# A change to a kernel

A Trainium2 kernel in Tile for eight cores. Each change is traced through the code before it is run; then its result is given, and at the end why.

## The inputs

From the reference program:

~~~python
D_MODEL = 1024
BATCH = 1
SEQ = 1024
DEPTH = 2
CHUNK = 64
Q_BLOCK = 128
HEAD_DIM = 64
H_SB = 6
H_SW = 6
H_SW_KV = 2
SW_GROUP = H_SW // H_SW_KV
WINDOW = 128
W_CHUNKS = WINDOW // CHUNK
H_DIFF = 4
DIFF_QK_DIM = HEAD_DIM // 2
DIFF_V_DIM = HEAD_DIM
SB_W = H_SB * HEAD_DIM
SW_Q_W = H_SW * HEAD_DIM
SW_KV_W = H_SW_KV * HEAD_DIM
DF_QK_W = H_DIFF * 2 * DIFF_QK_DIM
DF_V_W = H_DIFF * DIFF_V_DIM
IN_WIDTHS = (SB_W, SB_W, SB_W, SW_Q_W, SW_KV_W, SW_KV_W, DF_QK_W, DF_QK_W, DF_V_W)
IN_WIDTH = SB_W * 3 + SW_Q_W + 2 * SW_KV_W + 2 * DF_QK_W + DF_V_W
MIX_WIDTH = SB_W + SW_Q_W + DF_V_W
D_FF = 4 * D_MODEL
NUM_BUCKETS = 32
MAX_DISTANCE = 128
N_BIAS_HEADS = H_SW + H_DIFF
EPS = 1e-6
NEG = -1e30
kernel_name = 'hybrid_stickbreak_swa_sink_diffattn_block'
_drawn_inputs = setup_float32
def setup_float32(seed: int = 0) -> dict:
    key = jax.random.key(0)
    ks = jax.random.split(key, 12)
    f32 = jnp.float32
    x = jax.random.normal(ks[0], (BATCH, SEQ, D_MODEL), f32)
    rel_bias = 0.5 * jax.random.normal(ks[1], (NUM_BUCKETS, N_BIAS_HEADS), f32)
    norm1_g = 1.0 + 0.02 * jax.random.normal(ks[2], (DEPTH, D_MODEL), f32)
    w_in = jax.random.normal(ks[3], (DEPTH, D_MODEL, IN_WIDTH), f32) * D_MODEL ** -0.5
    sw_sink = 0.5 * jax.random.normal(ks[4], (DEPTH, H_SW), f32)
    diff_lambda = 0.1 * jax.random.normal(ks[5], (DEPTH, 4, DIFF_QK_DIM), f32)
    diff_norm_g = 1.0 + 0.02 * jax.random.normal(ks[6], (DEPTH, DIFF_V_DIM), f32)
    w_out = jax.random.normal(ks[7], (DEPTH, MIX_WIDTH, D_MODEL), f32) * MIX_WIDTH ** -0.5
    norm2_g = 1.0 + 0.02 * jax.random.normal(ks[8], (DEPTH, D_MODEL), f32)
    w_up = jax.random.normal(ks[9], (DEPTH, D_MODEL, D_FF), f32) * D_MODEL ** -0.5
    w_down = jax.random.normal(ks[10], (DEPTH, D_FF, D_MODEL), f32) * D_FF ** -0.5
    final_g = 1.0 + 0.02 * jax.random.normal(ks[11], (D_MODEL,), f32)
    return {'x': x, 'rel_bias': rel_bias, 'norm1_g': norm1_g, 'w_in': w_in, 'sw_sink': sw_sink,
            'diff_lambda': diff_lambda, 'diff_norm_g': diff_norm_g, 'w_out': w_out,
            'norm2_g': norm2_g, 'w_up': w_up, 'w_down': w_down, 'final_g': final_g}
def setup_float32(seed=0):
    import zlib
    import numpy as np
    out = dict(_drawn_inputs(seed))
    spreads = {}
    factors = {'norm1_g': 2.804, 'sw_sink': 64.0, 'diff_norm_g': 6.01, 'final_g': 7.99, 'norm2_g': 2.7}
    for name, (base, spread) in spreads.items():
        noise = np.random.default_rng([zlib.crc32(name.encode()), seed]).standard_normal(out[name].shape)
        drawn = base * np.exp(spread * noise) if base else spread * noise
        out[name] = __import__('jax').numpy.asarray(drawn.astype(out[name].dtype))
    for name, factor in factors.items():
        out[name] = (out[name] * factor).astype(out[name].dtype)
    return out
def setup_inputs():
    return {k: jnp.asarray(v).astype(jnp.bfloat16) for k, v in setup_float32(0).items()}
~~~

## The kernel

This version passes the check below.

~~~python
import math
import ml_dtypes
import numpy as np
import concourse.bass as bass
from concourse import mybir
F32 = mybir.dt.float32
BF = mybir.dt.bfloat16
HF = mybir.dt.float16
AF = mybir.ActivationFunctionType
OP = mybir.AluOpType
AX = mybir.AxisListType
GROUPS = [list(range(8))]
EPS = 1e-6
NEG = -1e30
DEPTH = 2
TX0 = 1040
TXL = 1320
BUCKETS = [(-1100, -91, 15), (-90, -64, 14), (-63, -46, 13), (-45, -32, 12), (-31, -23, 11), (-22, -16, 10),
           (-15, -12, 9), (-11, -8, 8), (-7, -7, 7), (-6, -6, 6), (-5, -5, 5), (-4, -4, 4), (-3, -3, 3),
           (-2, -2, 2), (-1, -1, 1), (0, 0, 0), (1, 1, 17), (2, 2, 18), (3, 3, 19), (4, 4, 20), (5, 5, 21),
           (6, 6, 22), (7, 7, 23), (8, 11, 24), (12, 15, 25), (16, 22, 26), (23, 31, 27), (32, 45, 28),
           (46, 63, 29), (64, 90, 30), (91, 1099, 31)]
ALL = ("core_a", "core_b", "hbm")
def input_shard_spec():
    return {"w_up": (None, None, ALL), "w_down": (None, ALL, None)}
def _consts():
    bf = ml_dtypes.bfloat16
    p = np.arange(128)
    key = 8 * (p % 16) + p // 16
    cols = {}
    def put(name, a):
        full = np.zeros((128, a.shape[1]), np.float32)
        full[: a.shape[0]] = a
        cols[name] = full
    put("ident", np.eye(128))
    put("tri", -(key[:, None] >= key[None, :]).astype(np.float32))
    put("negones", -np.ones((128, 128)))
    put("ones_d", np.full((128, 128), 2.0 ** -10))
    put("blk64", (p[:, None] // 64 == p[None, :] // 64) / 64.0)
    put("permD", (p[:, None] == (32 * (p // 32) + 31 - p % 32)[None, :]).astype(np.float32))
    cc, hd, i = p // 64, (p % 64) // 8, p % 8
    a = np.zeros((48, 128), np.float32)
    sk = np.zeros((6, 128), np.float32)
    for m in range(128):
        if hd[m] < 6:
            a[hd[m] * 8 + 7 - i[m], m] = 1
            sk[hd[m], m] = 1
    put("A", a)
    put("A0", a * (cc == 0))
    put("A1", a * (cc > 0))
    put("S", sk)
    m64 = np.zeros((128, 64), np.float32)
    for m in range(128):
        m64[m, (m // 64) * 32 + m % 32] = 1
    put("M64", m64)
    pa = np.zeros((128, 128), np.float32)
    pb = np.zeros((128, 128), np.float32)
    for m in range(128):
        r, j = m // 16, m % 16
        if j < 8:
            pa[r * 16 + j + 8, m] = 1
        else:
            pb[r * 16 + j - 8, m] = 1
    put("PA", pa)
    put("PB", pb)
    dm = np.zeros((128, 256), np.float32)
    for m in range(128):
        c = (31 - m % 32) // 8
        for kb in range(2):
            kk = kb * 128 + key
            dm[m, kb * 128:(kb + 1) * 128] = np.where(kk // 64 <= c, 0.0, NEG)
    put("dmask", dm)
    mcol = (p // 32) % 2
    put("coef", np.stack([1.0 - mcol, -1.0 * mcol], 1))
    off, blob, n = {}, [], 0
    for k, v in cols.items():
        off[k] = (n, v.shape[1])
        n += v.shape[1]
        blob.append(v)
    blob = np.concatenate(blob, 1).astype(bf)
    e = np.zeros((32, TXL + 8), np.float32)
    rel = np.arange(TXL + 8) - TX0
    for lo, hi, b in BUCKETS:
        e[b] = (rel >= lo) & (rel <= hi)
    mk = np.zeros((8, 128, 384), np.float32)
    R, j = p // 16, p % 16
    for rank in range(8):
        jq = np.arange(16)
        v = np.where((j[:, None] < jq[None, :]) | ((j[:, None] == jq[None, :]) & (R[:, None] < rank)), 0.0, NEG)
        lo, hi = np.full((128, 32), 0.0), np.full((128, 32), NEG)
        lo[:, :16] = v
        hi[:, 16:] = v
        z32 = np.zeros((128, 32))
        mk[rank] = np.concatenate([lo, z32, lo, z32, hi, z32, hi, z32, lo, lo, hi, hi], 1)
    return off, blob, e.astype(bf), mk.astype(bf)
def bc(ap, shape):
    return ap.broadcast_to(shape)
def kernel(tc, ins, outs):
    nc = tc.nc
    out = outs[0]
    x = ins["x"]
    off, blob_np, e_np, mk_np = _consts()
    blob_d = nc.inline_tensor(blob_np, name="cblob")
    e_d = nc.inline_tensor(e_np, name="conehot")
    mk_d = nc.inline_tensor(mk_np, name="cmask")
    tdram = nc.dram_tensor("tbias", (10, TXL), BF)
    from contextlib import ExitStack
    with ExitStack() as es:
        cp = es.enter_context(tc.sbuf_pool(name="cp", bufs=1))
        wk = es.enter_context(tc.sbuf_pool(name="wk", bufs=1))
        ps = es.enter_context(tc.psum_pool(name="ps", bufs=1))
        nosync = mybir.DependencyInfo(mybir.DependencyClass.NoSync, mybir.DependencyReason.DATA)
        pe = {}
        def mm(o, l, r, start, stop=True, after=None):
            ins_ = nc.tensor.matmul(o, l, r, start=start, stop=stop, skip_group_check=True)
            if after is not None:
                tc.add_manual_dep(ins_.ins, after.ins.name, nosync, reason="psum group order")
            if pe.get("pin") is not None:
                tc.add_manual_dep(ins_.ins, pe["pin"].ins.name, nosync, reason="issue order")
                pe["pin"] = None
            pe["last"] = ins_
            return ins_
        def W(shape, dt, tag, bufs=1):
            return wk.tile(shape, dt, name=tag, tag=tag, bufs=bufs)
        def pm(dt=F32):
            return ps.tile([128, 512 if dt == F32 else 1024], dt, name="pm", tag="a", bufs=5)
        def pp():
            return ps.tile([128, 512], F32, name="pp", tag="p", bufs=2)
        zero = cp.tile([128, 128], BF, name="zero")
        nc.gpsimd.memset(zero[:], 0.0)
        def po_bank():
            t = ps.tile([128, 512], F32, name="po", tag="o", bufs=1)
            return t, mm(t[:], zero[:], blob[:, 0:512], True)
        nc.scalar.preload_act_table_set("natural_log_exp_and_others")
        epst = cp.tile([128, 1], F32, name="epst")
        nc.vector.memset(epst[:], EPS)
        qZ, qS = [], []
        for h in range(2):
            z_ = cp.tile([128, 3, 2, 64], HF, name=f"qZ{h}")
            s_ = cp.tile([128, 8, 2, 24], HF, name=f"qS{h}")
            nc.gpsimd.memset(z_[:], 0.0)
            nc.gpsimd.memset(s_[:], 0.0)
            qZ.append(z_)
            qS.append(s_)
        pid = nc.sync.partition_id()
        xr = W([128, 1024], BF, "ru", 2)
        nc.sync.dma_start(out=xr[:], in_=x[0].rearrange("(l r) d -> r l d", r=8)[bass.ds(pid, 1)].squeeze(0))
        blob = cp.tile([128, blob_np.shape[1]], BF, name="blob")
        nc.scalar.dma_start(out=blob[:], in_=blob_d[:, :])
        def C(name, rows=128):
            o, n = off[name]
            return blob[0:rows, o:o + n]
        eoh = W([32, TXL // 2], BF, "ee", 3)
        eoh2 = W([32, TXL // 2], BF, "ee", 3)
        relb = cp.tile([32, 10], BF, name="relb")
        def load_tables():
            nc.sync.dma_start(out=relb[:], in_=ins["rel_bias"][:, :])
            nc.sync.dma_start(out=eoh[:], in_=e_d[:, bass.ds(7 - pid, TXL // 2)])
            nc.sync.dma_start(out=eoh2[:], in_=e_d[:, bass.ds(7 + TXL // 2 - pid, TXL // 2)])
        def win_cols(l, t, cols, after=None, ev=None):
            src = ins["w_in"][l].rearrange("(k p) n -> p k n", p=128)
            first = None
            for a, b in cols:
                if ev is not None:
                    nc.vector.tensor_copy(t[0:1, 0, a:a + 1], ev)
                if after is not None and first is None:
                    nc.sync.dma_start(out=t[0:1, 0, a:a + 1], in_=after)
                d_ = nc.sync.dma_start(out=t[:, :, a:b], in_=src[:, :, a:b])
                if after is not None and first is not None:
                    tc.add_manual_dep(d_.ins, first.ins.name, nosync, reason="dma queue order")
                first = first or d_
        KCOLS = ((384, 768), (1536, 1664), (2048, 2304))
        QCOLS = ((0, 384), (1152, 1536), (1792, 2048))
        VCOLS = ((768, 1152), (1664, 1792), (2304, 2560))
        def load_win(l, after=None):
            t = cp.tile([128, 8, 2560], BF, name="win", tag="win", bufs=1)
            if after is None:
                win_cols(l, t, KCOLS)
                load_tables()
                win_cols(l, t, QCOLS)
            else:
                win_cols(l, t, KCOLS + QCOLS + VCOLS, after)
            return t
        gsrc = cp.tile([40, 128], BF, name="gsrc")
        for n_, nm in enumerate(("norm1_g", "norm2_g")):
            nc.scalar.dma_start(out=gsrc[n_ * 16:(n_ + 1) * 16, :],
                                in_=ins[nm][:, :].rearrange("l (d p) -> (l d) p", p=128))
        nc.scalar.dma_start(out=gsrc[32:40, :], in_=ins["final_g"][:].rearrange("(d p) -> d p", p=128))
        win = [load_win(0)]
        mask = cp.tile([128, 384], BF, name="mask")
        nc.sync.dma_start(out=mask[:], in_=mk_d[bass.ds(pid, 1), :, :].squeeze(0))
        snk = cp.tile([6, 2], BF, name="snk")
        nc.sync.dma_start(out=snk[:], in_=ins["sw_sink"][:, :].rearrange("l h -> h l"))
        lamt = cp.tile([128, 256], BF, name="lamt")
        nc.sync.dma_start(out=lamt[:], in_=ins["diff_lambda"][:, :, :].rearrange("l a d -> (l a d)").partition_broadcast(128))
        dg = cp.tile([128, 2], BF, name="dg")
        for hh in range(2):
            nc.sync.dma_start(out=dg[64 * hh:64 * hh + 64, :], in_=ins["diff_norm_g"][:, :].rearrange("l d -> d l"))
        wup, wdn, wout = [], [], []
        def gate(t, src):
            nc.sync.dma_start(out=t, in_=src)
        def hold(t, src, dve=False):
            if dve:
                nc.vector.tensor_copy(t, src)
            else:
                nc.scalar.copy(t, src)
        def load_wout(l, ev0, ev1, dve=False):
            wo = cp.tile([128, 8, 1024], BF, name="wout", tag="wout", bufs=1)
            src = ins["w_out"][l]
            hold(wo[0:1, 0, 0:1], ev0, dve)
            nc.sync.dma_start(out=wo[:, 0:3, :], in_=src[0:384].rearrange("(k p) n -> p k n", p=128))
            for r0 in (0, 64):
                hold(wo[r0:r0 + 1, 3, 0:1], ev1, dve)
            hold(wo[0:1, 6, 0:1], ev1, dve)
            for kv in range(2):
                nc.sync.dma_start(out=wo[64 * kv:64 * kv + 64, 3:6, :],
                                  in_=src[384 + 192 * kv:384 + 192 * kv + 192].rearrange("(k p) n -> p k n", p=64))
            nc.sync.dma_start(out=wo[:, 6:8, :], in_=src[768:1024].rearrange("(k p) n -> p k n", p=128))
            wout.append(wo)
        def load_up(l, ev):
            wu = cp.tile([128, 8, 512], BF, name="wup", tag="wup", bufs=1)
            hold(wu[0:1, 0, 0:1], ev)
            nc.sync.dma_start(out=wu[:], in_=ins["w_up"][l].rearrange("(k p) n -> p k n", p=128))
            wup.append(wu)
        def load_dn(l, ev=None, after=None):
            wd = cp.tile([128, 4, 1024], BF, name="wdn", tag="wdn", bufs=2)
            if ev is not None:
                hold(wd[0:1, 0, 0:1], ev)
            else:
                nc.sync.dma_start(out=wd[0:1, 0, 0:1], in_=after)
            nc.sync.dma_start(out=wd[:], in_=ins["w_down"][l].rearrange("(k p) n -> p k n", p=128))
            wdn.append(wd)
        identh = cp.tile([128, 128], HF, name="identh")
        nc.vector.tensor_copy(identh[:], C("ident"))
        gT = cp.tile([128, 40], F32, name="gT")
        pg = pm(BF)
        nc.tensor.transpose(pg[:, 0:40], gsrc[:], C("ident", 40)[:, 0:40])
        nc.vector.tensor_copy(gT[:], pg[:, 0:40])
        def gain(base):
            return bc(gT[:, base:base + 8].unsqueeze(2), [128, 8, 64])
        px_ = pm(BF)
        px = px_[:].rearrange("p (a b) -> p a b", b=128)
        for d in range(8):
            nc.tensor.transpose(px[:, d, :], xr[:, d * 128:(d + 1) * 128], C("ident"))
        xT = []
        for h in range(2):
            t = W([128, 8, 64], F32, f"xT{h}", 2)
            nc.vector.tensor_copy(t[:], px[:, :, 64 * h:64 * h + 64])
            xT.append(t)
        biasD = cp.tile([128, 2, 1024], BF, name="biasD")
        bsw = cp.tile([128, 2, 128], BF, name="bsw")
        sink = cp.tile([128, 2], F32, name="sink")
        coef = cp.tile([128, 2], F32, name="coef")
        gainp = cp.tile([128, 2], F32, name="gainp")
        def setup_tables():
            tb = W([10, TXL // 2], BF, "ee", 3)
            tb2 = W([10, TXL // 2], BF, "ee", 3)
            half = TXL // 2
            for tt, eo in ((tb, eoh), (tb2, eoh2)):
                for a in range(0, half, 512):
                    n = min(512, half - a)
                    pt = pm()
                    mm(pt[0:10, 0:n], relb[:], eo[:, a:a + n], True)
                    nc.vector.tensor_copy(tt[:, a:a + n], pt[0:10, 0:n])
            nc.scalar.dma_start(out=tdram[:, 0:half], in_=tb[:, 0:half])
            nc.scalar.dma_start(out=tdram[:, half:], in_=tb2[:, 0:half])
            yield
            tdh = tdram[:, :]
            def toep(h0, dims, start):
                a = tdh[h0, 0:8]
                return bass.AP(tensor=a.tensor, offset=a.offset + start, ap=dims)
            nc.gpsimd.memset(bsw[:], 0.0)
            bwn = cp.tile([48, 2, 128], BF, name="bwn")
            for v, base in ((0, -64), (1, 0)):
                nc.sync.dma_start(out=bwn[:, v, :], in_=toep(0, [[TXL, 6], [8, 8], [1, 128]], base - 56 + TX0 - 7))
            bns = []
            for mg in range(2):
                bn = W([128, 1024], BF, "ru", 2)
                bns.append(bn)
                for hh in range(2):
                    nc.sync.dma_start(out=bn[64 * hh:64 * hh + 64, :],
                                      in_=toep(6 + 2 * mg + hh, [[0, 2], [8, 32], [1, 1024]], -768 - 8 * 31 + TX0 - 7))
            yield
            nc.gpsimd.memset(bwn[:, 1, 64:128], NEG)
            for v in range(2):
                i_ = nc.vector.tensor_copy(bsw[0:48, v, :].rearrange("p (r j) -> p r j", j=16),
                                           bwn[:, v, :].rearrange("p (j r) -> p r j", r=8))
                tc.add_manual_dep(i_.ins, last["q"].ins.name, nosync, reason="issue order")
            for mg in range(2):
                bn = bns[mg]
                src = bn[:].rearrange("p (k j r) -> p k r j", j=16, r=8)
                dst = biasD[:, mg, :].rearrange("p (k r j) -> p k r j", r=8, j=16)
                for kb in range(8):
                    if kb < 6:
                        (nc.gpsimd if mg else nc.vector).tensor_copy(dst[:, kb], src[:, kb])
                    else:
                        dmk = C("dmask")[:, (kb - 6) * 128:(kb - 5) * 128].rearrange("p (r j) -> p r j", j=16)
                        nc.vector.tensor_tensor(dst[:, kb], src[:, kb], dmk, OP.add)
            pt = pm()
            mm(pt[:, 0:2], C("S", 6), snk[:], True)
            nc.vector.tensor_copy(sink[:], pt[:, 0:2])
            lpr = cp.tile([128, 2, 2, 32], F32, name="lpr")
            lv = lamt[:].rearrange("p (l a b d) -> p l a b d", l=2, a=2, b=2)
            nc.vector.tensor_tensor(lpr[:], lv[:, :, :, 0, :], lv[:, :, :, 1, :], OP.mult)
            ls = cp.tile([128, 2, 2], F32, name="ls")
            nc.vector.tensor_reduce(ls[:], lpr[:], AX.X, OP.add)
            le = cp.tile([128, 2, 2], F32, name="le")
            nc.scalar.activation(le[:], ls[:], AF.Exp)
            for l in range(DEPTH):
                li = 0.8 - 0.6 * math.exp(-0.3 * l)
                lam = cp.tile([128, 1], F32, name=f"lam{l}")
                nc.vector.tensor_tensor(lam[:], le[:, l, 0:1], le[:, l, 1:2], OP.subtract)
                nc.vector.tensor_scalar(lam[:], lam[:], float(li), None, OP.add)
                c0 = C("coef")
                nc.vector.tensor_tensor(lam[:], lam[:], c0[:, 1:2], OP.mult)
                nc.vector.tensor_tensor(coef[:, l:l + 1], lam[:], c0[:, 0:1], OP.add)
                nc.vector.tensor_scalar(gainp[:, l:l + 1], dg[:, l:l + 1], float(1.0 - li), None, OP.mult)
        sends = []
        def ordered_send(cc, *args, **kw):
            n0 = len(nc.cur_bb.bb.instructions)
            inc = cc.remote_dma_broadcast_einops(*args, **kw)
            new = [i for i in nc.cur_bb.bb.instructions[n0:]]
            if sends:
                tc.add_manual_dep(new[0], sends[-1].name, nosync, reason="send order")
            sends.append(new[-1])
            return inc
        def allgather(dst, src, pattern, stream, **kw):
            with tc.collective(replica_groups=GROUPS, shared_outs=[dst], sems=1, stream=stream) as cc:
                (recv,) = cc.sems
                inc = ordered_send(cc, dst, src, remote_sem=recv, repeat=pattern, **kw)
                cc.wait_inc(recv, inc, acquire=[dst])
        def rsq(o, i, power=-0.5):
            t = W([128, 128], F32, "lnt", 2)
            n = 1
            for d in i.shape[1:]:
                n *= d
            tv = t[:, 0:n]
            if len(i.shape) == 3:
                tv = tv.rearrange("p (a b) -> p a b", a=i.shape[1])
            nc.scalar.activation(tv, i, AF.Ln, bias=epst[:])
            nc.scalar.activation(o, tv, AF.Exp, scale=power)
        def rms(xT32, tag, power=-0.5, pcs=((0, 4), (4, 8))):
            xsq = W([128, 8, 64], BF, "xsq", 1)
            pr = pm()
            for d0, d1 in pcs:
                nc.scalar.activation(xsq[:, d0:d1], xT32[:, d0:d1], AF.Square)
                for d in range(d0, d1):
                    mm(pr[:, 0:64], C("ones_d"), xsq[:, d, :], d == 0, d == 7)
            rb = W([128, 64], F32, tag, 2)
            rsq(rb[:], pr[:, 0:64], power)
            return rb
        last = {}
        KT, V, KTf, KT5, qD = {}, {}, {}, {}, {}
        def inproj(l, h, split=False):
            w = win[l]
            xg = W([128, 8, 64], F32, "ru", 2)
            for ds_ in (slice(0, 4), slice(4, 8)):
                nc.vector.tensor_tensor(xg[:, ds_], xT[h][:, ds_], gain(l * 8)[:, ds_], OP.mult)
            rb = rms(xT[h], "rb")
            hT = W([128, 8, 64], HF, "hT", 2)
            for ds_ in (slice(0, 4), slice(4, 8)):
                nc.vector.tensor_tensor(hT[:, ds_], xg[:, ds_], bc(rb[:].unsqueeze(1), [128, 4, 64]), OP.mult)
            last[f"h{h}"] = hT
            if split:
                yield
            if l == 0 and h == 0:
                warm(7)
            KTo = W([128, 384], HF, f"KTo{h}")
            kc = [384, 512, 640, 1536, 2048, 2176]
            pk = pp()
            for t in range(6):
                for k in range(8):
                    mm(pk[:, t * 64:(t + 1) * 64], w[:, k, kc[t]:kc[t] + 128], hT[:, k, :], k == 0, k == 7)
            for a, b in ((0, 3), (3, 6)):
                o = KTo[:].rearrange("p (j t k) -> p t k j", j=16, t=6)[:, a:b]
                i = pk[:, a * 64:b * 64].rearrange("p (t k j) -> p t k j", t=b - a, k=4)
                if a:
                    nc.vector.tensor_copy(o, i)
                else:
                    nc.scalar.copy(o, i)
            KT[h] = W([128, 8, 384], HF, f"KT{h}")
            allgather(KT[h][:], KTo[:], "R p f -> S p R f", f"k{h}")
            last[f"K{h}"] = KTo
            KTf[h] = KT[h][:].rearrange("p r f -> p (r f)")
            KT5[h] = KT[h][:].rearrange("p r (j t k) -> p t k r j", j=16, t=6)
            yield
            pq = pp()
            for t in range(8):
                o_ = pq[:, t * 64:(t + 1) * 64]
                if 3 <= t < 6:
                    for kv in range(2):
                        for k in range(8):
                            c0 = 1152 + 192 * kv + 64 * (t - 3)
                            mm(o_[64 * kv:64 * kv + 64, :], w[:, k, c0:c0 + 64], hT[:, k, :], k == 0, k == 7)
                    continue
                c0 = t * 128 if t < 3 else 1792 + (t - 6) * 128
                for k in range(8):
                    mm(o_, w[:, k, c0:c0 + 128], hT[:, k, :], k == 0, k == 7)
            for hh in range(2):
                hs = slice(64 * hh, 64 * hh + 64)
                nc.scalar.mul(qZ[h][hs, :, hh, :], pq[hs, 0:192].rearrange("p (a b) -> p a b", a=3), 0.125)
                nc.vector.tensor_scalar(qS[h][hs, :, hh, :].rearrange("p c (g i) -> p g c i", g=3),
                                        pq[hs, 192:384].rearrange("p (g c i) -> p g c i", g=3, c=8), 0.125, None, OP.mult)
            qD[h] = W([128, 2, 64], HF, f"qD{h}")
            last["q"] = nc.scalar.mul(qD[h][:], pq[:, 384:512].rearrange("p (a b) -> p a b", a=2), 32 ** -0.5)
            yield
            Vo = W([128, 384], HF, f"Vo{h}")
            pv = pp()
            f2 = None
            for k in range(8):
                mm(pv[0:64, 0:384], hT[:, k, :], w[:, k, 768:1152], k == 0, k == 7)
            for k in range(8):
                i_ = mm(pv[64:128, 0:128], hT[:, k, :], w[:, k, 1664:1792], k == 0, k == 7, after=f2)
                f2 = f2 or i_
            for k in range(8):
                mm(pv[64:128, 128:384], hT[:, k, :], w[:, k, 2304:2560], False, k == 7, after=f2)
            nc.scalar.copy(Vo[:], pv[:, 0:384])
            last[f"V{h}"] = Vo
            V[h] = W([128, 8, 384], HF, f"V{h}")
            allgather(V[h][:], Vo[:], "R (a j) f -> S (R j) a f", f"v{h}", sizes={"j": 16})
            yield
        NO, TR = C("negones"), C("tri")
        def attn_sb(l, h, mixT, getpo):
            def blk(t, kb, nm):
                if nm == "F" or kb < 2:
                    return t[:, kb * 128:kb * 128 + 128].rearrange("p (a b) -> p a b", a=2)
                c0 = 256 + (kb - 2) * 64
                return t[:, c0:c0 + 64].rearrange("p (a b) -> p a b", a=2)
            def front(name, pr):
                kh = 0 if name == "F" else h
                z = pm()
                first = None
                n = 512 if name == "F" else 384
                if name == "D":
                    first = mm(z[:, 0:384], C("ident"), mask[:], True)
                for kb in range(4):
                    lhs = KTf[kh][:, pr * 4 + kb:pr * 4 + kb + 127 * 24 + 1:24]
                    r = qZ[h][:, pr, :, :] if name == "F" or kb < 2 else qZ[h][:, pr, :, 32:64]
                    i_ = mm(blk(z, kb, name), lhs, r, first is None, after=first)
                    first = first or i_
                ee = W([128, 512], F32, "ee", 3)
                nb = W([128, 512], HF, "nb", 3)
                nc.scalar.activation(ee[:, 0:n], z[:, 0:n], AF.Abs)
                nc.scalar.activation(ee[:, 0:n], ee[:, 0:n], AF.Exp, scale=-1.0)
                nc.scalar.activation(ee[:, 0:n], ee[:, 0:n], AF.Ln, bias=1.0)
                nc.vector.scalar_tensor_tensor(nb[:, 0:n], z[:, 0:n], 0.0, ee[:, 0:n], OP.max, OP.add)
                return z, nb, first, n
            def rep4(ap, k):
                return bc(ap.unsqueeze(1), [128, k] + list(ap.shape[1:]))
            def suffix(name, bank, nbD=None):
                z, nb, f, n = bank
                mm(z[:, 0:n], TR, nb[:, 0:n], False, after=f)
                if name == "D":
                    mm(blk(z, 2, "D"), NO, blk(nb, 3, "D"), False, after=f)
                    mm(blk(z, 0, "D"), NO, blk(nb, 1, "D"), False, after=f)
                    late = z[:, 0:256].rearrange("p (k a c) -> p k a c", k=2, a=2)[:, :, :, 32:]
                    for kb2 in (2, 3):
                        mm(late, NO, rep4(blk(nb, kb2, "D"), 2), False, after=f)
                else:
                    z3 = z[:].rearrange("p (k c) -> p k c", k=4)
                    for kb2 in range(1, 4):
                        mm(z3[:, 0:kb2], NO, rep4(nb[:, kb2 * 128:kb2 * 128 + 128], kb2), False, after=f)
                    mm(z3, NO, rep4(nbD[:], 4), False, after=f)
            def back(name, bank, pr):
                z, nb, f, n = bank
                po, pz_ = getpo()
                kh = 0 if name == "F" else h
                wT = W([128, 512], HF, "wT", 3)
                nc.scalar.activation(wT[:, 0:n], z[:, 0:n], AF.Exp)
                for kb in range(4):
                    for hh in range(2):
                        c0 = 32 if name == "D" and kb >= 2 else 0
                        mm(po[64 * hh:64 * hh + 64, 64 * pr + c0:64 * pr + 64],
                           V[kh][:, kb, pr * 128 + 64 * hh:pr * 128 + 64 * hh + 64],
                           blk(wT, kb, name)[:, hh, :], False, after=pz_)
            def fronts(pr):
                d = front("D", pr)
                if not h:
                    return d, None, None
                ff = front("F", pr)
                nbD = W([128, 128], HF, "nbD", 2)
                nb = d[1]
                nc.vector.tensor_tensor(nbD[:], nb[:, 0:128], nb[:, 128:256], OP.add)
                nl = nbD[:].rearrange("p (a c) -> p a c", a=2)[:, :, 32:]
                for kb2 in (2, 3):
                    nc.vector.tensor_tensor(nl, nl, blk(nb, kb2, "D"), OP.add)
                return d, ff, nbD
            ahead = 1 if h else 3
            nxt = [fronts(p_) for p_ in range(ahead)]
            yield
            for pr in range(3):
                d, ff, nbD = nxt.pop(0)
                suffix("D", d)
                if pr + ahead < 3:
                    nxt.append(fronts(pr + ahead))
                back("D", d, pr)
                yield
                if h:
                    suffix("F", ff, nbD)
                    back("F", ff, pr)
                    yield
            po, pz_ = getpo()
            nc.vector.tensor_copy(mixT[:, 0:3, :], po[:, 0:192].rearrange("p (a b) -> p a b", a=3))
        def attn_df(l, h, mixT, getpo):
            oD = W([128, 2, 64], F32, "oD", 2)
            units = [(2 * h + gl, gl, mg) for gl in range(2) for mg in range(2)]
            def score(g, gl, mg):
                nk = 256 * (g + 1)
                nm = W([128, 3], F32, "nm", 5)
                den = W([128, 3], F32, "den", 5)
                P_ = []
                pds = []
                for c0 in range(0, nk, 512):
                    n = min(512, nk - c0)
                    pd = pm()
                    f = mm(pd[:, 0:n], C("permD"), biasD[:, mg, 1024 - nk + c0:1024 - nk + c0 + n], True)
                    kh, nb = c0 // 512, n // 128
                    for j in range(4):
                        i_ = nc.tensor.matmul(pd[32 * j:32 * j + 32, 0:n],
                                              qD[h][32 * j:32 * j + 32, mg, 32 * gl:32 * gl + 32],
                                              KT5[kh][32 * j:32 * j + 32, 4 + mg, 0:nb],
                                              start=False, stop=True, skip_group_check=True,
                                              tile_position=(32 * j, 32 * j))
                        tc.add_manual_dep(i_.ins, f.ins.name, nosync, reason="psum group order")
                    nc.vector.tensor_reduce(nm[:, kh:kh + 1], pd[:, 0:n], AX.X, OP.max, negate=True)
                    pds.append((pd, n, c0, kh))
                m_ = nm[:, 0:1]
                if len(pds) > 1:
                    m_ = nm[:, 2:3]
                    nc.vector.tensor_tensor(m_, nm[:, 0:1], nm[:, 1:2], OP.min)
                for pd, n, c0, kh in pds:
                    P_.append(W([128, 512], HF, "P_", 6))
                    nc.scalar.activation(P_[-1][:, 0:n], pd[:, 0:n], AF.Exp, bias=m_, accum_out=den[:, kh:kh + 1])
                d_ = den[:, 0:1]
                if len(pds) > 1:
                    nc.vector.tensor_tensor(d_, den[:, 0:1], den[:, 1:2], OP.add)
                nc.vector.reciprocal(den[:, 2:3], d_)
                nc.vector.tensor_tensor(den[:, 2:3], den[:, 2:3], coef[:, l:l + 1], OP.mult)
                D = W([128, 64], HF, "D", 5)
                nc.vector.tensor_scalar(D[:], C("M64"), den[:, 2:3], None, OP.mult)
                return nk, P_, D, gl, mg
            def post(nk, P_, D, gl, mg):
                po, pz_ = getpo()
                pa = pm()
                for kb in range(nk // 128):
                    mm(pa[:, kb * 64:(kb + 1) * 64], P_[kb // 4][:, kb % 4 * 128:(kb % 4 + 1) * 128], D[:], True)
                aT = W([128, 512], HF, "aT", 2)
                nc.vector.tensor_copy(aT[:, 0:nk // 2], pa[:, 0:nk // 2])
                c0 = 192 + (mg * 2 + gl) * 64
                for kb in range(nk // 128):
                    mm(po[:, c0:c0 + 64], V[kb // 4][:, 4 + kb % 4, 128 + mg * 128:256 + mg * 128],
                       aT[:, kb * 64:(kb + 1) * 64], False, after=pz_)
            ahead = 2 if h else 4
            nxt = [score(*u_) for u_ in units[:ahead - 1]]
            yield
            for u in range(4):
                if u + ahead - 1 < 4:
                    nxt.append(score(*units[u + ahead - 1]))
                post(*nxt.pop(0))
                yield
            po, pz_ = getpo()
            for hh in range(2):
                s_ = po[64 * hh:64 * hh + 64, 192:448].rearrange("p (m g c) -> p m g c", m=2, g=2)[:, :, :, 32 * hh:32 * hh + 32]
                nc.vector.tensor_copy(oD[64 * hh:64 * hh + 64].rearrange("p m (g c) -> p m g c", g=2), s_)
            sqD = W([128, 128], BF, "sqD", 2)
            nc.vector.tensor_tensor(sqD[:].rearrange("p (a b) -> p a b", a=2), oD[:], oD[:], OP.mult)
            pn = pm()
            mm(pn[:, 0:128], C("blk64"), sqD[:], True)
            rD = W([128, 2, 64], F32, "rD", 2)
            rsq(rD[:], pn[:, 0:128].rearrange("p (a b) -> p a b", a=2))
            nc.vector.scalar_tensor_tensor(mixT[:, 6:8, :], oD[:], gainp[:, l:l + 1], rD[:], OP.mult, OP.mult)
        def attn_sw(l, h, mixT):
            pw = pm()
            p4 = pw[:].rearrange("p (a b) -> p a b", b=128)
            if h:
                f = mm(p4, C("A"), bc(bsw[:, 0:1, :], [128, 4, 128]), True)
            else:
                f = mm(p4[:, 1:4, :], C("A"), bc(bsw[:, 0:1, :], [128, 3, 128]), True)
                mm(p4[:, 0, :], C("A0"), bsw[:, 1, :], False, after=f)
                mm(p4[:, 0, :], C("A1"), bsw[:, 0, :], False, after=f)
            for c in range(8):
                o_ = p4[64 * (c % 2):64 * (c % 2) + 48, c // 2, :]
                lq = qS[h][:, c].rearrange("p a b -> p (a b)")
                kk = KT5[h][:, 3]
                if c % 2 or (c == 0 and h == 0):
                    mm(o_, lq, kk[:, c // 2], False, after=f)
                else:
                    o3 = o_.rearrange("p (r j) -> p r j", j=16)
                    prev = kk[:, c // 2 - 1] if c else KT5[0][:, 3, 3]
                    mm(o3[:, :, 0:8], lq, prev[:, :, 8:16], False, after=f)
                    mm(o3[:, :, 8:16], lq, kk[:, c // 2, :, 0:8], False, after=f)
            yield
            mx = W([128, 4], F32, "mx", 2)
            nc.vector.tensor_reduce(mx[:], p4, AX.X, OP.max)
            nc.vector.tensor_scalar(mx[:], mx[:], sink[:, l:l + 1], -1.0, OP.max, OP.mult)
            Pw = W([128, 4, 128], HF, "Pw", 2)
            dn = W([128, 4], F32, "dn", 2)
            for t in range(4):
                nc.scalar.activation(Pw[:, t, :], p4[:, t, :], AF.Exp, bias=mx[:, t:t + 1], accum_out=dn[:, t:t + 1])
            e2 = W([128, 4], F32, "e2", 2)
            nc.scalar.activation(e2[:], mx[:], AF.Exp, bias=sink[:, l:l + 1])
            nc.vector.tensor_tensor(dn[:], dn[:], e2[:], OP.add)
            nc.vector.reciprocal(dn[:], dn[:])
            yield
            pt = pm(HF)
            for t in range(4):
                nc.vector.tensor_scalar(Pw[:, t, :], Pw[:, t, :], dn[:, t:t + 1], None, OP.mult)
                nc.tensor.transpose(pt[:, t * 128:(t + 1) * 128], Pw[:, t, :], identh[:])
            PT = W([128, 512], HF, "PT", 2)
            nc.vector.tensor_copy(PT[:], pt[:, 0:512])
            yield
            V2 = W([128, 4, 128], HF, "V2", 2)
            p2 = pm()
            if h:
                mm(p2[:, 0:128], C("PA"), V[0][:, 7, 0:128], True)
                mm(p2[:, 0:128], C("PB"), V[1][:, 4, 0:128], False)
            o2 = p2[:, 128:512].rearrange("p (a b) -> p a b", b=128)
            mm(o2, C("PA"), V[h][:, 4:7, 0:128], True)
            mm(o2, C("PB"), V[h][:, 5:8, 0:128], False)
            lo2 = 0 if h else 1
            nc.vector.tensor_copy(V2[:, lo2:], p2[:, lo2 * 128:].rearrange("p (a b) -> p a b", b=128))
            pw = pm()
            if (l, h) == (0, 0):
                warm(3, 256)
            for c in range(8):
                if c == 0 and h == 0:
                    lv_ = V[0][:, 4, 0:128]
                elif c % 2:
                    lv_ = V[h][:, 4 + c // 2, 0:128]
                else:
                    lv_ = V2[:, c // 2, :]
                mm(pw[:, c * 48:c * 48 + 48], lv_, PT[:, c * 64:c * 64 + 48], True)
            for kv in range(2):
                o = mixT[64 * kv:64 * kv + 64, 3:6, :].rearrange("p g (c i) -> p g c i", i=8)
                s = pw[64 * kv:64 * kv + 64, 0:384].rearrange("p (c v g i) -> p v g c i", v=2, g=3, i=8)[:, kv]
                nc.vector.tensor_copy(o, s)
        x2, rb2, xall = {}, {}, {}
        stores = []
        def outproj(l, h, mixT):
            po = pp()
            f = None
            x2[h] = W([128, 8, 64], F32, f"xT{h}", 2)
            x2g = W([128, 8, 64], BF, f"x2g{h}")
            xall[h] = [W([128, 8, 256], BF, f"xall{h}{p_}") for p_ in range(2)]
            for ms, ds_ in (((3, 4, 5, 0, 1, 2), range(8)), ((6, 7), range(4)), ((6, 7), range(4, 8))):
                for m in ms:
                    for d in ds_:
                        i_ = mm(po[:, d * 64:(d + 1) * 64], wout[l][:, m, d * 128:(d + 1) * 128], mixT[:, m, :],
                                f is None, after=f)
                        f = f or i_
                if len(ds_) == 8:
                    continue
                d0 = ds_[0]
                sl = slice(d0, d0 + 4)
                p_ = d0 // 4
                nc.vector.tensor_tensor(x2[h][:, sl], xT[h][:, sl],
                                        po[:, d0 * 64:d0 * 64 + 256].rearrange("p (a b) -> p a b", b=64), OP.add)
                nc.vector.tensor_tensor(x2g[:, sl], x2[h][:, sl], gain(16 + l * 8)[:, sl], OP.mult)
                allgather(xall[h][p_][:], x2g[:, sl].rearrange("p a b -> p (a b)"), "R p f -> S p R f", f"x{h}{p_}")
            rb2[h] = rms(x2[h], f"rb2{h}", -1.0, pcs=((0, 4), (4, 8)))
        def mlp(l, h):
            xa = [t[:].rearrange("p r (k c) -> p r k c", k=4) for t in xall[h]]
            up = W([128, 4, 512], BF, "up", 1)
            pieces = [(0, 4), (4, 8)]
            y = [W([128, 8, 256], BF, f"y{p_}", 1) for p_ in range(2)]
            yr = []
            for f in range(4):
                pu = pp()
                for k in range(8):
                    mm(pu[:], wup[l][:, k, f * 128:(f + 1) * 128], xa[k // 4][:, :, k % 4, :], k == 0, k == 7)
                ru = W([128, 512], F32, "ru", 2)
                nc.scalar.activation(ru[:], pu[:], AF.Relu)
                nc.vector.tensor_tensor(up[:, f, :], pu[:], ru[:], OP.mult)
                yield
            for d in range(8):
                py = pp()
                for f in range(4):
                    mm(py[:], wdn[l][:, f, d * 128:(d + 1) * 128], up[:, f, :], f == 0, f == 3)
                p_ = [i for i, (d0, d1) in enumerate(pieces) if d0 <= d < d1][0]
                dd = d - pieces[p_][0]
                o = y[p_][:, :, dd * 64:(dd + 1) * 64]
                s = py[:].rearrange("p (a b) -> p a b", b=64)
                if d % 2:
                    last["y"] = nc.scalar.copy(o, s)
                else:
                    nc.vector.tensor_copy(o, s)
                if d == pieces[p_][1] - 1:
                    yr.append(W([128, 8, 256], BF, f"xall{h}{p_}"))
                    with tc.collective(replica_groups=GROUPS, shared_outs=[yr[p_][:]], sems=1, stream=f"y{h}{p_}") as cc:
                        (recv,) = cc.sems
                        inc = ordered_send(cc, yr[p_][:], y[p_][:].rearrange("p r f -> p (r f)"), remote_sem=recv,
                                           rearrange="R p (S f) -> S p R f")
                        cc.wait_inc(recv, inc, acquire=[yr[p_][:]])
                if d < 7:
                    yield
            yield
            ty = W([128, 8, 64], F32, "ru", 2)
            xT[h] = W([128, 8, 64], F32, f"xT{h}", 2)
            for p_, (d0, d1) in enumerate(pieces):
                sl = slice(d0, d1)
                ysum = pm()
                for r in range(8):
                    mm(ysum[:, 0:256], C("ident"), yr[p_][:, r, :], r == 0, r == 7)
                nc.vector.tensor_tensor(ty[:, sl], ysum[:, 0:256].rearrange("p (a b) -> p a b", b=64),
                                        bc(rb2[h][:].unsqueeze(1), [128, d1 - d0, 64]), OP.mult)
                nc.vector.tensor_tensor(xT[h][:, sl], x2[h][:, sl], ty[:, sl], OP.add)
        def final(h):
            rb = rms(xT[h], "rb", pcs=((0, 4), (4, 8)))
            tg = W([128, 8, 64], F32, "ru", 2)
            for d0, d1 in ((0, 4), (4, 8)):
                nc.vector.tensor_tensor(tg[:, d0:d1], xT[h][:, d0:d1], gain(32)[:, d0:d1], OP.mult)
            tb = W([128, 8, 64], BF, "xg", 2)
            for b0 in (0, 2):
                tb4, tg4 = (t_[:].rearrange("p (a b) c -> p a b c", a=2)[:, :, b0:b0 + 2] for t_ in (tb, tg))
                nc.vector.tensor_tensor(tb4, tg4, bc(rb[:].unsqueeze(1).unsqueeze(1), [128, 2, 2, 64]), OP.mult)
            pt = pm(BF)
            for d in (0, 1, 4, 5, 2, 3, 6, 7):
                nc.tensor.transpose(pt[64 * (d // 4):64 * (d // 4) + 64, (d % 4) * 128:(d % 4 + 1) * 128], tb[:, d, :], C("ident"))
            fo = W([128, 512], BF, f"x2g{h}")
            for p_ in range(2):
                fs = slice(256 * p_, 256 * p_ + 256)
                nc.vector.tensor_copy(fo[:, fs], pt[:, fs])
                oall = W([128, 3072], BF, f"{'KT' if h else 'V'}{p_}")[:, 0:2048].rearrange("p (r f) -> p r f", r=8)
                allgather(oall, fo[:, fs], "R p f -> S p R f", f"f{h}{p_}")
                stores.append((oall, h, p_))
        def store(behind=None):
            od = out[0].rearrange("(l r) d -> l r d", r=8)
            for oall, h, p_ in stores:
                for dh in range(2):
                    c0 = dh * 512 + p_ * 256
                    o1 = oall[64 * dh:64 * dh + 1, 0, 0:1]
                    if behind is not None:
                        i_ = nc.scalar.copy(o1, o1)
                        tc.add_manual_dep(i_.ins, behind.ins.name, nosync, reason="store order")
                    nc.sync.dma_start(out=od[64 * h:64 * h + 64, :, c0:c0 + 256], in_=oall[64 * dh:64 * dh + 64])
            stores.clear()
        def rr(gens):
            gens = list(gens)
            while gens:
                for g in list(gens):
                    try:
                        next(g)
                        yield
                    except StopIteration:
                        gens.remove(g)
        def attn(l, h, split=False):
            mixT = W([128, 8, 64], HF, "mixT", 2)
            bank = []
            def getpo():
                if not bank:
                    bank.append(po_bank())
                return bank[0]
            gens = [attn_df(l, h, mixT, getpo), attn_sb(l, h, mixT, getpo), attn_sw(l, h, mixT)]
            yield from rr(gens if (l, h) != (0, 0) else [gens[1], gens[0], gens[2]])
            if split:
                yield "out"
            if (l, h) == (0, 0):
                warm(5, 256)
            outproj(l, h, mixT)
        def run(g):
            for _ in g:
                pass
        def until_out(g):
            while next(g) != "out":
                pass
        def warm(n, c=512):
            t = pp()
            for _ in range(n):
                mm(t[:, 0:c], zero[:], blob[:, 0:c], True)
        def steps(g, n):
            for _ in range(n):
                if next(g, "end") == "end":
                    return
        def alternate(gm, ga, n, every, per, lag=None):
            marks = [pe["last"]]
            while n > 0:
                steps(ga, every)
                marks.append(pe["last"])
                for _ in range(min(n, per)):
                    if lag is not None:
                        pe["pin"] = marks[max(0, len(marks) - 1 - lag)]
                    steps(gm, 1)
                n -= per
        i0, i1 = inproj(0, 0), inproj(0, 1)
        warm(3)
        steps(i0, 1)
        st = setup_tables()
        steps(st, 1)
        steps(i1, 1)
        win_cols(0, win[0], VCOLS[0:1], ev=last["K1"][0:1, 4:5])
        steps(i0, 1)
        steps(st, 1)
        win_cols(0, win[0], VCOLS[1:], ev=last["K1"][0:1, 4:5])
        steps(i1, 1)
        run(st)
        a0 = attn(0, 0, True)
        for n in range(3):
            steps(a0, 1)
            if not n:
                pe["pin"] = pe["last"]
                warm(14)
                mark = pe["last"]
            pe["pin"] = mark
        pe["pin"] = mark
        run(i0)
        pe["pin"] = None
        load_wout(0, qD[1][0:1, 0, 0:1], last["V0"][0:1, 0:1])
        run(i1)
        load_up(0, last["V1"][0:1, 0:1])
        until_out(a0)
        a = attn(0, 1)
        steps(a, 3)
        run(a0)
        load_dn(0, after=xall[0][1][0:1, 0, 0:1])
        m = mlp(0, 0)
        steps(a, 2)
        alternate(m, a, 9, 1, 1)
        win.append(load_win(1, xall[0][1][0:1, 0, 0:1]))
        run(a)
        steps(m, 3)
        m1 = m
        m = mlp(0, 1)
        steps(m, 1)
        ev = rb2[1][0:1, 0:1]
        load_wout(1, ev, ev)
        load_dn(1, ev)
        steps(m, 3)
        load_up(1, ev)
        run(m1)
        steps(m, 2)
        i = inproj(1, 0)
        steps(i, 2)
        a = attn(1, 0, True)
        run(i)
        steps(a, 2)
        alternate(m, a, 6, 1, 1, 4)
        until_out(a)
        run(m)
        ys = pe["last"]
        i = inproj(1, 1, True)
        steps(i, 1)
        pe["pin"] = ys
        run(a)
        run(i)
        m = mlp(1, 0)
        steps(m, 1)
        a = attn(1, 1)
        steps(a, 3)
        alternate(m, a, 8, 1, 1, 4)
        run(a)
        run(m)
        m = mlp(1, 1)
        steps(m, 5)
        final(0)
        steps(m, 7)
        store(last["y"])
        run(m)
        final(1)
        store()
~~~

## The check

Each version is built for the chip and then run in the instruction-level simulator with its race detector on. The run must end, and the outputs must be finite and agree with the reference within bounds. A version can fail by a data race, a semaphore race, a deadlock, NaN or inf, wrong values, a read of memory that it has not written, or a refusal by the build. The simulator fills memory that was never written with NaN and refuses most reads of bytes that still belong to an earlier tile. Tile gives a tile its slot at its first write; tiles of one tag take their slots in the order in which the code first writes them, while other ready work may be reordered; a deadlock over slots is found when the kernel is built. The race detector takes semaphore waits and drains, with what follows from them, as order. Queue order serves between TensorE's matmuls and transposes, except in the row-tile case below; on another engine it does not order a compute instruction's write after an earlier compute instruction's read, whatever the distance. It also counts as data races, when nothing orders them, two engines on one PSUM bank and 32-partition quadrant, reads included; two matmuls from different row tiles of one tiling mode into one bank and quadrant; and two Pool instructions in which different Q7 cores both read or both write the same 16 partitions, the cores being counted from each operand's start partition. A wait on an engine's compute instruction covers its earlier compute instructions. Most reads of SBUF or PSUM bytes last written under another tensor's name are refused, padding included.

## Change 1, to the kernel above

~~~diff
--- before.py
+++ after.py
@@ -680,7 +680,10 @@
                 dd = d - pieces[p_][0]
                 o = y[p_][:, :, dd * 64:(dd + 1) * 64]
                 s = py[:].rearrange("p (a b) -> p a b", b=64)
-                if d % 2:
+                if l == 1 and h == 1 and d == 7:
+                    nc.vector.tensor_copy(o[:, 0:4], s[:, 0:4])
+                    last["y"] = nc.scalar.copy(o[:, 4:8], s[:, 4:8])
+                elif d % 2:
                     last["y"] = nc.scalar.copy(o, s)
                 else:
                     nc.vector.tensor_copy(o, s)
@@ -705,21 +708,28 @@
                                         bc(rb2[h][:].unsqueeze(1), [128, d1 - d0, 64]), OP.mult)
                 nc.vector.tensor_tensor(xT[h][:, sl], x2[h][:, sl], ty[:, sl], OP.add)
         def final(h):
-            rb = rms(xT[h], "rb", pcs=((0, 4), (4, 8)))
-            tg = W([128, 8, 64], F32, "ru", 2)
+            tb = W([128, 8, 64], BF, "xg", 2)
+            xsq = W([128, 8, 64], BF, "xsq", 1)
+            pr = pm()
+            pt = pm(BF)
+            if h:
+                warm(4)
             for d0, d1 in ((0, 4), (4, 8)):
-                nc.vector.tensor_tensor(tg[:, d0:d1], xT[h][:, d0:d1], gain(32)[:, d0:d1], OP.mult)
-            tb = W([128, 8, 64], BF, "xg", 2)
-            for b0 in (0, 2):
-                tb4, tg4 = (t_[:].rearrange("p (a b) c -> p a b c", a=2)[:, :, b0:b0 + 2] for t_ in (tb, tg))
-                nc.vector.tensor_tensor(tb4, tg4, bc(rb[:].unsqueeze(1).unsqueeze(1), [128, 2, 2, 64]), OP.mult)
-            pt = pm(BF)
-            for d in (0, 1, 4, 5, 2, 3, 6, 7):
-                nc.tensor.transpose(pt[64 * (d // 4):64 * (d // 4) + 64, (d % 4) * 128:(d % 4 + 1) * 128], tb[:, d, :], C("ident"))
+                nc.scalar.activation(xsq[:, d0:d1], xT[h][:, d0:d1], AF.Square)
+                nc.vector.tensor_tensor(tb[:, d0:d1], xT[h][:, d0:d1], gain(32)[:, d0:d1], OP.mult)
+                for d in range(d0, d1):
+                    mm(pr[:, 0:1], bc(xsq[:, d:d + 1, :], [128, 2, 64]), C("ones_d")[:, 0:1], d == 0, d == 7)
+                for d in range(d0, d1):
+                    nc.tensor.transpose(pt[64 * (d // 4):64 * (d // 4) + 64, (d % 4) * 128:(d % 4 + 1) * 128], tb[:, d, :], C("ident"))
+            rb = W([128, 1], F32, "rbf", 2)
+            rsq(rb[:], pr[:, 0:1])
             fo = W([128, 512], BF, f"x2g{h}")
             for p_ in range(2):
                 fs = slice(256 * p_, 256 * p_ + 256)
-                nc.vector.tensor_copy(fo[:, fs], pt[:, fs])
+                if p_:
+                    nc.scalar.activation(fo[:, fs], pt[:, fs], AF.Copy, scale=rb[:])
+                else:
+                    nc.vector.tensor_scalar(fo[:, fs], pt[:, fs], rb[:], None, OP.mult)
                 oall = W([128, 3072], BF, f"{'KT' if h else 'V'}{p_}")[:, 0:2048].rearrange("p (r f) -> p r f", r=8)
                 allgather(oall, fo[:, fs], "R p f -> S p R f", f"f{h}{p_}")
                 stores.append((oall, h, p_))
@@ -854,6 +864,7 @@
         final(0)
         steps(m, 7)
         store(last["y"])
+        warm(5)
         run(m)
         final(1)
         store()
~~~

### Trace

1. The diff, in order.
   - `mlp`: for l=1, h=1, d=7 the evacuation of `py` splits. VectorE copies `o[:, 0:4]`, ScalarE copies `o[:, 4:8]` and becomes `last["y"]`. It touches tag "p", `y1`, the y11 send and `store`.
   - `final`: the `rms` call, `tg` (tag "ru") and the pre-scaled `tb` go. New are direct uses of "xsq" and of a second "a" bank (`pr`, beside `pt`), `warm(4)` when h=1, a one-column sum with a broadcast stationary operand, transposes before scaling, and tag "rbf" [128,1].
   - Evacuation of `pt`: p_=0 on VectorE with a scalar multiply, p_=1 on ScalarE with `AF.Copy, scale=rb[:]`.
   - Driver: `warm(5)` after `store(last["y"])`.

2. The split copy. At d=7, `pieces` gives p_=1, dd=3, so `o = y[1][:, :, 192:256]`, shape [128,8,64]. `s` is [128,8,64] over the 512 columns of `py`. Parts 0:4 and 4:8 are disjoint and together cover all eight ranks, so the send `y[p_][:].rearrange("p r f -> p (r f)")` has both as producers. Can the two engines meet on the bank of `py`? The Trainium skill's PSUM page makes even two reads in one bank and quadrant a collision. Both operands are slices of one tile, and Tile orders any same-bank pair of two engines within a tensor. Closed by that dependency.

3. Which instruction is `last["y"]` when `store` runs? `steps(m, 5)` takes four `f` trips and d=0. `final(0)` follows. `steps(m, 7)` takes d=1..6 (six yields), then d=7, which has no yield in the loop, and stops at the yield after it. So `last["y"]` is the new ScalarE copy of `o[:, 4:8]`. `store` puts `nc.scalar.copy(o1, o1)` behind it by a NoSync edge, on the same engine and earlier in program order. No cycle arises.

4. Arithmetic of the new sum. `bc(xsq[:, d:d+1, :], [128, 2, 64])` is a stationary operand with 2·64 = 128 columns, column m being token m%64. The moving operand is `C("ones_d")[:, 0:1]`, 128 rows, one column of 2^-10. Output row m is sum over p of xsq[p,d,m%64]/1024. d=0 starts, d=1..6 accumulate, d=7 stops; 8·128 = 1024 features, so `pr[m,0]` is the mean square of token m%64. It lies per partition, duplicated in both halves.

5. Does that agree with `pt`? Transpose d puts feature p of token t at row 64*(d//4)+t, column (d%4)*128+p. Row 64·a+t needs the scale of token t, and `rb` row 64·a+t holds exactly that. d=0: rows 0-63, columns 0-127. d=5: rows 64-127, columns 128-255. d=7: rows 64-127, columns 384-511. p_=0 takes columns 0-255, which hold d=0,1,4,5, as `store` expects from `c0 = dh * 512 + p_ * 256`. The gain is per feature and already in `tb`. Scaling commutes with transposing; the cost is one bf16 rounding before and one after the scale, small beside the bf16 output.

6. Is the operand legal? Both matmul operands are bf16 in SBUF with 128 partitions, dim 0 steps one row, and the later dims are [0,2],[1,64] within one row. The SBUF page takes later dims as element steps along the partition, so a zero step is expressible. Output is fp32, [128,1], and 128 weights match 128 output partitions. Other stationary operands here are two-dimensional, and FWL wants a column step in a range; a zero outer step is a shape for which the Trainium skill does not name a refusal. It stays the least certain operand, with nothing printed that rejects it.

7. Accumulation bits. The `pr` matmuls alternate with bf16 transposes: sums d=0..3, transposes 0..3, sums 4..7, transposes 4..7. A bf16 transpose clears its bank's bits, which would spoil the partial sum if the bank were shared. `pr` and `pt` are separate live `pm()` tiles, each filling a bank (512·4 = 1024·2 = 2048 bytes). The four remaining sums still find their bits set. Transposes have 128 output columns, even and unit step, so pairs land in place. All use K=128, so no differing row tiles.

8. Slots. Tag "a" has five; `final` holds two from first write to evacuation, and neither waits on a third. `mlp` takes "a" only for `ysum`, later. "xsq" has one slot, last used by an `rms` whose readers do not depend on `final`. "xg" now has the same two tiles as before. "rbf" adds a few bytes; "ru" loses users. `warm` takes a "p" tile that nothing reads, so it frees once its matmuls end; the neighbouring `py` tiles free by their copies. No circular wait appears.

9. First writes. `tb` halves 0:4 and 4:8 are written before the transposes of those d; `xsq` likewise. Only `pr[:, 0:1]` is read, and only it is written. In `rsq`, n=1, so `tv` is `t[:, 0:1]`, written by Ln and read by Exp. `rb` is written fully by that Exp. `warm` reads `zero` and `blob`, both long written.

10. Evacuation. `tensor_scalar` reads bf16 PSUM with an fp32 [128,1] scalar into bf16 SBUF: legal. `AF.Copy` with a per-partition scale is func(scale·in), and the ScalarE page says copy is filler in every table set. ScalarE writes `rb` then reads it as scale: a same-engine read-after-write that needs a semaphore, and Tile generates it from the `rb` access. The two engines share the bank of `pt`, serialised as in step 2. `fo` halves are disjoint, and each allgather names its own half.

11. Weighing. No certain fault was found. The riskiest accesses are the broadcast stationary operand, carried by step 6's within-row steps, and the two-engine reads of `pt` and `py`, closed by Tile's same-bank ordering. The forecast is that the version passes, with a remaining chance of a build refusal on the operand shape.

Verdict before the run: it passes the check (chance of passing: 81 in 100).

### Result

The version was refused by the build.

~~~text
AssertionError: matmul: the stationary operand (lhsT) lowers to [[512, 128], [0, 2], [1, 64]], which must be a [K, M] pattern with exactly one free dimension (got 3 dims including the partition dim); slice or rearrange lhsT so its free dims merge (the compiler back end: "RHS AP can only have one free dimension")
~~~

## Trying a fix

Step 6 doubted this operand, yet passed it. The message's [[512, 128], [0, 2], [1, 64]] is `bc(xsq[:, d:d + 1, :], [128, 2, 64])`: 512 elements per partition row of `xsq`, then steps 0 and 1, which cannot merge into the single free dimension required. A repair can supply both 64-row halves through one-free-dimension stationaries; two 64-column matmuls need no larger `xsq`.

~~~diff
--- before.py
+++ after.py
@@ -719,5 +719,6 @@
                 nc.vector.tensor_tensor(tb[:, d0:d1], xT[h][:, d0:d1], gain(32)[:, d0:d1], OP.mult)
                 for d in range(d0, d1):
-                    mm(pr[:, 0:1], bc(xsq[:, d:d + 1, :], [128, 2, 64]), C("ones_d")[:, 0:1], d == 0, d == 7)
+                    for r0 in (0, 64):
+                        mm(pr[r0:r0 + 64, 0:1], xsq[:, d, :], C("ones_d")[:, 0:1], d == 0, d == 7)
                 for d in range(d0, d1):
                     nc.tensor.transpose(pt[64 * (d // 4):64 * (d // 4) + 64, (d % 4) * 128:(d % 4 + 1) * 128], tb[:, d, :], C("ident"))
~~~

Each stationary `xsq[:, d, :]` is 128 partitions by 64 contiguous elements. The halves write quadrants 0-1 and 2-3, so each start at d=0 clears only its own bits, and all 128 rows of `pr[:, 0:1]` get written. Both use K=128, hence one row tile. No SBUF or PSUM is added. `pq` already writes such halves. The remaining risk is a hidden fault in the one-column moving operand or the ScalarE copy with a tensor scale. Chance of passing: 87 in 100.

The patched version passed the check.

The run confirms that two 64-column stationaries pass and that the one-column moving operand and the ScalarE copy with a tensor scale hold in the check; the patched version was not run on a chip. The patch cures the fault for the check and keeps the whole change. It gives up only the single matmul per `d`: each `final` issues 16 sum matmuls in place of 8. No other printed stationary operand needs mending.

## Why change 1 failed

The deciding rule comes from the message: outside the DoubleRow perf modes, a stationary operand is a `[K, M]` pattern, so all that follows its partition dimension must reduce to one step and count. Before the change `rms` met it by passing `xsq[:, d, :]` on the moving side, with `C("ones_d")` stationary. In the patched version each chain's start at `d == 0` clears only its own quadrants' bits, by the Trainium skill's PSUM page.

On a chip. The build refuses this version, so no program exists and nothing reaches a chip.

The trace in hindsight. Step 6 went wrong. It wrote out the later dims, called the operand the least certain one, and let it pass because "nothing printed" rejected it. That closes a question on the absence of a rule. The SBUF page's dim-0 rule fixes where later dims land; that a zero step can be written there does not show that a matmul takes such a pattern on its stationary side.

The printed code gave a hint: the other `mm` and `matmul` calls hand the stationary side one free dimension, strided ones such as `KTf[kh][:, pr * 4 + kb:pr * 4 + kb + 127 * 24 + 1:24]` included. `qS` is even flattened by `rearrange("p a b -> p (a b)")` before use, while broadcasts (`rep4`, `bc(bsw[:, 0:1, :], [128, 4, 128])`) stand only on the moving side.

Step 6 also gave the later dims as if they were those of both operands; the moving one is a single column. Step 11 repeats the wrong closing. Step 8 holds in two places only for `final(0)`: before `final(1)` the last user of "xsq" is `final(0)`, not an `rms`, and the `ysum` tiles of `mlp(1, 1)` come earlier, not later. Neither bears on the refusal, and the patched version passed with both as they are.

To carry over. When a change puts a broadcast or multi-dimensional view on a matmul's stationary side, reduce it to step and count pairs and check that its free dims merge into one. A zero-step dim beside a longer run does not merge.
